# Two transformer layers with differential and forgetting attention and SwiGLU FFN

A Trainium2 kernel in Tile, and a series of changes to it. Each change is traced through the code, then its result is given.

The kernel runs two layers over 512 tokens; each holds an attention part with four differential and eight forgetting heads, then a SwiGLU feed-forward part. Operands are split into an F32R high part, copied by ScalarE, and a low part, subtracted by VectorE or GpSimd, and three matmuls accumulate each projection product in PSUM. In the attention part, `Plan` models engine clocks, latencies and slots, and `run` emits the ops in the order it works out, pinned with `tc.keep_in_program_order`. Data hazards are tracked from the access history of each tile in emission order, and pools with fixed `bufs` hand a tile its slot at its first write. PSUM is shared by tag "g" with four banks and tags "s" and "t" with two each.

## The inputs

The reference program's inputs, by name, type and shape:

~~~text
x: float32 [1, 512, 1024]
positions: int32 [1, 512]
attn_pre_g: float32 [2, 1024]
w_in: float32 [2, 1024, 3080]
forget_bias: float32 [2, 8]
lam_q1: float32 [2, 64]
lam_k1: float32 [2, 64]
lam_q2: float32 [2, 64]
lam_k2: float32 [2, 64]
diff_sub_g: float32 [2, 128]
w_out: float32 [2, 1024, 1024]
attn_post_g: float32 [2, 1024]
ffn_pre_g: float32 [2, 1024]
w_gate: float32 [2, 1024, 2816]
w_up: float32 [2, 1024, 2816]
w_down: float32 [2, 2816, 1024]
ffn_post_g: float32 [2, 1024]
~~~

## The kernel

This version passes the check below. Parts that the changes do not touch are left out, as marked.

~~~python
import itertools
import math
from contextlib import ExitStack, nullcontext
import numpy as np
import concourse.bass as bass
import concourse.tile as tile
from concourse import mybir
from concourse._compat import with_exitstack
F32 = mybir.dt.float32
F32R = mybir.dt.float32r
I32 = mybir.dt.int32
AF = mybir.ActivationFunctionType
ALU = mybir.AluOpType
P = 128
S = 512
NT = S // P
D = 1024
KT = D // P
DFF = 2816
FT = DFF // P
DEPTH = 2
HD = 64
NDIFF = 4
NFOX = 8
QA, KA, VA, QB, KB, VB = 0, 512, 1024, 1536, 2048, 2560
WCH = 1024
ROT = 16
TAIL = 4
WARM = 14
START = "g0 w0 x1 w1 x2 w2 x3 w3"
W_ENG = (0, 1, 0, 1, 1, 1, 1, 1)
SQE = "AV"
VA_C, VA_T = 4, 1
VAG1 = (0, 2, 4, 6)
KSPLIT = 4
WSTAGS = ("hl12", "hl13", "hl14", "hl15")
EPS = 1e-6
BIG = 1e30
MAGIC = 12582912.0
C_ID, C_M, C_F, NKEEP, C_U = 0, 128, 640, 641, 641
NCONST = 1153
PAIRED = [*range(8, 16), *range(8), *range(16, 32)]
FILL = "d0 d1 d2 v1 d3 f0 v0 f1 f2 f3"
NRAW, NW2, NRC = 2, 8, 2
MARGIN, PEX, T0 = 50.0, 20.0, 10000.0
FOX_STEPS, AHEAD_T, AHEAD_BIAS, AHEAD_SCORES = 6, 6, 3, 2
LAG_T, LAG_PV, LAG_SS = 1, 2, 3
FILLER, URGENT = 1e6, -100
LATENCY = dict(AA=153, VV=127, VA=128, AV=141, AG=159, GV=60, GA=75, VG=155, PA=200, PV=200, PG=200,
               VP=220, AP=220, GP=220)
class Op:
    def __init__(self, eng, dur, fn, deps, key, take, give, lat):
        self.eng, self.dur, self.fn, self.key, self.take, self.give, self.lat = eng, dur, fn, key, take, give, lat
        self.users, self.after, self.left, self.ready, self.end = [], [], 0, 0.0, None
        for d in deps:
            d.users.append(self)
            self.left += 1
class Plan:
    def __init__(self, slots, margin):
        self.free = {k: [0.0] * n for k, n in slots.items()}
        self.margin, self.ops, self.last = margin, [], {}
    def add(self, eng, dur, fn, deps=(), key=0.0, take=(), give=(), lat=0.0, order="", ready=0.0):
        o = Op(eng, dur, fn, deps, key, take, give, lat)
        o.ready = ready
        for x in order.split():
            if x in self.last:
                self.last[x].after.append(o)
                o.left += 1
            self.last[x] = o
        self.ops.append(o)
        return o
    def slots_at(self, o):
# ... lines 73 to 78 left out
        return t
    def run(self, pin, first):
        clock = dict.fromkeys("VAGQ", 0.0)
        clock["P"] = first
        cands = {e: [o for o in self.ops if o.eng == e and not o.left] for e in clock}
        todo = len(self.ops)
        while todo:
            best = None
# ... lines 87 to 123 left out
            if isinstance(ins, list):
                for x in ins:
                    pin(x())
            elif ins is not None:
                pin(ins)
def _two_pi_parts():
    x = 2.0 * math.pi
    c1 = math.floor(x * 2 ** 9) / 2 ** 9
    c2 = math.floor((x - c1) * 2 ** 21) / 2 ** 21
    c3 = float(np.float32(x - c1 - c2))
    return c1, c2, c3
def _constants():
    c = np.zeros((P, NCONST), np.float32)
    r = np.arange(P)
    c[:, C_ID:C_ID + P] = np.eye(P, dtype=np.float32)
# ... lines 139 to 148 left out
def hymba_block(ctx, tc, x_d, pos_d, apre_d, win_d, fb_d, lq1_d, lk1_d, lq2_d, lk2_d, dsg_d, wout_d, apost_d,
                fpre_d, wg_d, wu_d, wd_d, fpost_d, con_d, out_d):
    nc = tc.nc
    count = itertools.count()
    PE, V, A, G = nc.tensor, nc.vector, nc.scalar, nc.gpsimd
    cpool = ctx.enter_context(tc.tile_pool(name="cpool", bufs=1))
    wpool = ctx.enter_context(tc.tile_pool(name="wpool", bufs=3))
    gpool = ctx.enter_context(tc.tile_pool(name="gpool", bufs=2))
    tpool = ctx.enter_context(tc.tile_pool(name="tpool", bufs=NW2))
    spool = ctx.enter_context(tc.tile_pool(name="spool", bufs=6))
    dpool = ctx.enter_context(tc.tile_pool(name="dpool", bufs=1, space=bass.MemoryType.DRAM))
    psg = ctx.enter_context(tc.tile_pool(name="psg", bufs=4, space=bass.MemoryType.PSUM))
    psa = ctx.enter_context(tc.tile_pool(name="psa", bufs=2, space=bass.MemoryType.PSUM))
    def bank_g(name):
        return psg.tile([P, S], F32, name=name, tag="g")
    def bank_s(name):
        return psa.tile([P, S], F32, name=name, tag="s")
    def bank_t(name):
        return psa.tile([P, S], F32, name=name, tag="t")
    def half_tile(name, dt=F32):
        return tpool.tile([P, S], dt, name=name, tag="w2")
    pinned = [False]
    def mm(out, a, b, start, stop):
        ins = PE.matmul(out, a, b, start=start, stop=stop)
        if pinned[0]:
            tc.keep_in_program_order(ins)
    def transpose(out, a, idn):
        ins = PE.transpose(out, a, idn)
        if pinned[0]:
            tc.keep_in_program_order(ins)
    xs = cpool.tile([P, NT, D], F32, name="xs")
    hT_h = cpool.tile([P, KT, S], F32R, name="hT_h")
    hT_l = cpool.tile([P, KT, S], F32R, name="hT_l")
    con = cpool.tile([P, NKEEP], F32, name="con")
    upr = cpool.tile([P, S], F32R, name="upr")
    cosT = cpool.tile([P, S], F32, name="cosT")
    sinT = cpool.tile([P, S], F32, name="sinT")
    nhalf = cpool.tile([P, 1], F32, name="nhalf")
    epst = cpool.tile([P, 1], F32, name="epst")
    halfpi = cpool.tile([P, 1], F32, name="halfpi")
    nlam = cpool.tile([P, DEPTH], F32, name="nlam")
    fbb = cpool.tile([P, DEPTH, NFOX], F32, name="fbb")
    dsg = cpool.tile([P, DEPTH], F32, name="dsg")
    ident = con[:, C_ID:C_ID + P]
    mask = con[:, C_M:C_M + S]
    ones_r = upr[:, P:2 * P]
    def gain(src, l, name):
        t = gpool.tile([P, D], F32, name=name, tag="gain")
        tc.keep_in_program_order(nc.sync.dma_start(t, src[l].partition_broadcast(P)))
        return t
    xv = x_d.rearrange("b (t p) d -> p (b t) d", p=P)
    V.memset(cosT, 0.0)
    G.memset(nhalf, -0.5)
    G.memset(epst, EPS)
    G.memset(halfpi, math.pi / 2)
    def load_w(src, shape, name, eng=None, dst=None, raw=None):
        n = int(np.prod(shape[1:]))
        def t(tag, dt):
            w = wpool.tile([P, WCH], dt, name=f"{tag}_{name}", tag=tag)[:, :n]
            return w.rearrange("p (a b) -> p a b", a=shape[1])
        if raw is None:
            w = wpool.tile([P, WCH], F32, name=f"wr_{name}", tag="wr", bufs=NRAW)[:, :n]
            raw = w.rearrange("p (a b) -> p a b", a=shape[1])
        hi, lo = dst or (t("wh", F32R), t("wl", F32R))
        nc.sync.dma_start(raw, src)
        A.copy(hi, raw)
        (eng or V).tensor_sub(lo, raw, hi.bitcast(F32))
        return hi, lo
    def split(hi, lo, src):
        A.copy(hi, src)
        V.tensor_sub(lo, src, hi.bitcast(F32))
    CH = (slice(0, S), slice(S, D))
    def rstd_of(s2, name):
        r = spool.tile([P, 1], F32, name=f"r_{name}", tag="rstd")
        v = spool.tile([P, 1], F32, name=f"v_{name}", tag="rv")
        G.tensor_scalar(v, s2[:, 0:1], scalar1=s2[:, 1:2], scalar2=EPS, op0=ALU.add, op1=ALU.add)
        G.tensor_tensor(r, v, nhalf, op=ALU.pow)
        return r
    def square_sum(s2, z, src):
        junk = tpool.tile([P, S], F32, name=f"junk{next(count)}", tag="junk", bufs=1)
        A.activation(junk, src, AF.Square, scale=1.0 / 32.0, accum_out=s2[:, z:z + 1])
    def pre_norm(t, g, name):
        h = [half_tile(f"h_{name}{t}{z}") for z in range(2)]
        s2 = spool.tile([P, 2], F32, name=f"ss_{name}{t}", tag="ss")
        for z, c in enumerate(CH):
            square_sum(s2, z, xs[:, t, c])
        r = rstd_of(s2, f"{name}{t}")
        for z, c in enumerate(CH):
            V.scalar_tensor_tensor(h[z], xs[:, t, c], r, g[:, c], op0=ALU.mult, op1=ALU.mult)
        return h
    def pre_T(t, h, name, zs=(0, 1)):
        for z in zs:
            ps = (bank_s if z and name[0] == "a" else bank_t)(f"hp_{name}{t}{z}")
            for k in range(4):
                transpose(ps[:, k * P:(k + 1) * P], h[z][:, k * P:(k + 1) * P], ident)
            psv = ps.rearrange("p (k q) -> p k q", k=4)
            dst = (slice(None), slice(4 * z, 4 * z + 4), slice(t * P, (t + 1) * P))
            with tc.high_priority(100) if name[0] == "f" else nullcontext():
                split(hT_h[dst], hT_l[dst], psv)
    def first_half(t, b0, name):
        s2 = spool.tile([P, 2], F32, name=f"s2_{name}{t}", tag="ss2")
        square_sum(s2, 0, b0)
        return s2
    def post_norm(t, b0, b1, s2, g, name, y0=None, store=False):
        if y0 is None:
            y0 = half_tile(f"y0_{name}{t}")
            V.tensor_mul(y0, b0, g[:, CH[0]])
        square_sum(s2, 1, b1)
        y1 = half_tile(f"y1_{name}{t}")
        V.tensor_mul(y1, b1, g[:, CH[1]])
        r = rstd_of(s2, f"{name}{t}")
        for c, yc in zip(CH, (y0, y1)):
            V.scalar_tensor_tensor(xs[:, t, c], yc, r, xs[:, t, c], op0=ALU.mult, op1=ALU.add)
            if store:
                nc.sync.dma_start(out_d[t * P:(t + 1) * P, c], xs[:, t, c])
    def proj_T(src_w, col, name):
        wh, wl = load_w(src_w[:, col:col + P].rearrange("(k p) n -> p k n", p=P), [P, KT, P], name)
        ps = bank_g(f"pj_{name}")
        def part(c=slice(0, S), ks=range(KT)):
            for k in ks:
                mm(ps[:, c], wh[:, k], hT_h[:, k, c], k == 0, False)
                mm(ps[:, c], wh[:, k], hT_l[:, k, c], False, False)
                mm(ps[:, c], wl[:, k], hT_h[:, k, c], False, k == KT - 1)
        return ps, part
    wva = {}
    bva = {}
    def va(t, *cs):
        for c in cs:
            if c == 0:
                bva[t] = bank_g(f"va{next(count)}")
            tk = slice(t * P, (t + 1) * P)
            for k in (2 * c, 2 * c + 1):
                mm(bva[t], hT_h[:, k, tk], wva[k][0], k == 0, False)
                mm(bva[t], hT_h[:, k, tk], wva[k][1], False, False)
                mm(bva[t], hT_l[:, k, tk], wva[k][0], False, k == KT - 1)
    for l in range(DEPTH):
        win = win_d[l]
        with ExitStack() as actx:
            ap = actx.enter_context(tc.tile_pool(name=f"att{l}", bufs=1, reuse_waits="tile"))
            def rbuf(tag, dt, name):
                return ap.tile([P, S], dt, name=f"{name}_{l}", tag=tag, bufs=NRC if tag == "rc" else 1)
            def q_tile(nm):
                return ap.tile([P, 2, S], F32R, name=f"{nm}_{l}", tag="qs", bufs=2)
            def k_tile(nm):
                return ap.tile([P, 2, 2, S], F32R, name=f"{nm}_{l}", tag="ks", bufs=2)
            mixed_d = ap.tile([P, NDIFF, S], F32, name=f"mixd{l}", tag="v8", bufs=5)
            if l == 0:
                raw_v = ap.tile([P, NDIFF, S], F32, name=f"rawv{l}", tag="v8", bufs=5)
            vd_h = ap.tile([P, NT, S], F32R, name=f"vdh{l}", tag="v8", bufs=5)
            vd_l = ap.tile([P, NT, S], F32R, name=f"vdl{l}", tag="v8", bufs=5)
            HALF = (slice(0, HD), slice(HD, P))
            def dV(n):
                return 68 + 1.04 * n
            def dA(n):
                return 60 + 0.83 * n
            def dG(n):
                return 120 + 2.15 * n
            plan = Plan(dict(wr=NRAW, w=3, g=4, s=2, t=2, e=NW2, rc=NRC, rd=1, qs=2, ks=2, pt=2, v8=2), MARGIN)
            add = plan.add
            vd, tab = [], []
            def vd_split(t, deps, ready=0.0):
                a = add("A", dA(S), lambda: A.copy(vd_h[:, t], bva[t]), deps, key=-50, ready=ready)
                vd.append(add("V", dV(S), lambda: V.tensor_sub(vd_l[:, t], bva[t], vd_h[:, t].bitcast(F32)), [a],
                              key=-50, give=["g"]))
            def rstd_ops(s2, deps, key):
                r = spool.tile([P, 1], F32, name=f"r_s{next(count)}", tag="rstd")
                v = spool.tile([P, 1], F32, name=f"v_s{next(count)}", tag="rv")
                a = add("G", 262, lambda: G.tensor_scalar(v, s2[:, 0:1], scalar1=s2[:, 1:2], scalar2=EPS, op0=ALU.add,
                                                          op1=ALU.add), deps, key=key)
                return r, add("G", 462, lambda: G.tensor_tensor(r, v, nhalf, op=ALU.pow), [a], key=key, lat=80)
            def start():
                plan.free.update(g=[0.0] * 3, v8=[0.0], qs=[], ks=[])
                g0 = gpool.tile([P, D], F32, name="g_apre0", tag="gain")
                def dma(dst, src, n, order="ld"):
                    return add("Q", max(460, 1.43 * n), lambda: nc.sync.dma_start(dst, src), key=0, lat=2000,
                               order=order)
                xl = {0: [dma(xs[:, 0, c], xv[:, 0, c], S) for c in CH]}
                idd = dma(con[:, :P], con_d[:, :P], P)
                def w_load(c):
                    raw = (mixed_d, raw_v)[c // 2][:, 2 * (c % 2):2 * (c % 2) + 2]
                    if c == 0:
                        dst = q_tile("wva0h"), q_tile("wva0l")
                    elif c < 3:
                        w = k_tile(f"wva{c}")
                        dst = w[:, 0], w[:, 1]
                    else:
                        dst = [wpool.tile([P, WCH], F32R, name=f"{x}_va3", tag=x).rearrange("p (a b) -> p a b", a=2)
                               for x in ("wh", "wl")]
                    hi, lo = dst
                    d = dma(raw, win[2 * c * P:(2 * c + 2) * P, VA:VA + S].rearrange("(k p) n -> p k n", p=P), 2 * S)
                    ops = []
                    for k in range(2):
                        wva[2 * c + k] = hi[:, k], lo[:, k]
                        a = add("A", dA(S), lambda k=k: A.copy(hi[:, k], raw[:, k]), [d], key=-85 + c,
                                take=["w"] if c == 3 and k == 0 else [], order="hi w" if c == 3 and k == 0 else "")
                        E = "VG"[W_ENG[2 * c + k]]
                        ops += [a, add(E, {"V": dV, "G": dG}[E](S), lambda k=k, E={"V": V, "G": G}[E]: E.tensor_sub(
                            lo[:, k], raw[:, k], hi[:, k].bitcast(F32)), [a], key=-85 + c)]
                    return ops
                wl = {}
                for item in START.split():
                    z = int(item[1])
                    if item[0] == "g":
                        gd = dma(g0, apre_d[0].partition_broadcast(P), D)
                    elif item[0] == "x":
                        xl[z] = [dma(xs[:, z], xv[:, z], D)]
                    else:
                        wl[z] = w_load(z)
                zeros = cosT.bitcast(mybir.dt.bfloat16)
                warm = [add("P", 425, lambda: mm(bank_w, zeros[:, :P], zeros[:, :S], True, True), key=2e6)
                        for _ in range(WARM)]
                bank_w = bank_g("warm")
                add("P", 0, lambda: None, warm, key=2e6, give=["g"])
                hT = {}
                for t in range(NT):
                    key = -90 + t
                    s2 = spool.tile([P, 2], F32, name=f"ss_a0{t}", tag="ss")
                    st = {}
                    def sq(z, t=t, s2=s2, st=st):
                        def fn():
                            if SQ[z] == "A":
                                junk = tpool.tile([P, S], F32, name=f"junk{next(count)}", tag="junk", bufs=1)
                                return A.activation(junk, xs[:, t, CH[z]], AF.Square, scale=1.0 / 32.0,
                                                    accum_out=s2[:, z:z + 1])
                            st[z] = half_tile(f"h_a0{t}{z}")
                            x = xs[:, t, CH[z]]
                            return V.tensor_tensor_reduce(out=st[z], in0=x, in1=x, scale=1.0 / 1024.0, scalar=0.0,
                                                          op0=ALU.mult, op1=ALU.add, accum_out=s2[:, z:z + 1])
                        return fn
                    SQ = "AA" if t == 0 else SQE
                    q = []
                    for z in range(2):
                        d = [xl[t][z if t == 0 else 0]]
                        if SQ[z] == "A":
                            q.append(add("A", 580, sq(z), d, key=key))
                        else:
                            q.append(add("V", dV(S) + 10, sq(z), d, key=key, take=["e"]))
                    r, rd = rstd_ops(s2, q, key)
                    for z in range(2):
                        def norm(z=z, t=t, r=r, st=st):
                            if z not in st:
                                st[z] = half_tile(f"h_a0{t}{z}")
                            return V.scalar_tensor_tensor(st[z], xs[:, t, CH[z]], r, g0[:, CH[z]], op0=ALU.mult,
                                                          op1=ALU.mult)
                        def tr(z=z, t=t, st=st):
                            st["b", z] = ps = (bank_t, bank_s)[z](f"hp_a0{t}{z}")
                            for k in range(4):
                                transpose(ps[:, k * P:(k + 1) * P], st[z][:, k * P:(k + 1) * P], ident)
                        def hi(z=z, t=t, st=st):
                            psv = st["b", z].rearrange("p (k q) -> p k q", k=4)
                            return A.copy(hT_h[:, 4 * z:4 * z + 4, t * P:(t + 1) * P], psv)
                        def lo(z=z, t=t, st=st):
                            psv = st["b", z].rearrange("p (k q) -> p k q", k=4)
                            dst = slice(None), slice(4 * z, 4 * z + 4), slice(t * P, (t + 1) * P)
                            return V.tensor_sub(hT_l[dst], psv, hT_h[dst].bitcast(F32))
                        v = add("V", 663, norm, [rd, gd], key=key, take=["e"] if SQ[z] == "A" else [])
                        p = add("P", 436, tr, [v, idd], key=key, take=["ts"[z]], give=["e"])
                        a = add("A", dA(S), hi, [p], key=key)
                        hT[t, z] = [a, add("V", dV(S), lo, [a], key=key, give=["ts"[z]])]
                done = {}
                for t in range(NT):
                    for c in range(4):
# ... lines 411 to 418 left out
            def tables():
                key = -20
                x = {}
                def op(eng, dur, fn, deps, **kw):
                    return add(eng, dur, fn, deps, key=key, **kw)
                def get(name, dst, src, n, dt=F32):
                    def fn():
                        x[name] = half_tile(name, dt) if dst is None else dst
                        return nc.sync.dma_start(x[name], src)
                    return add("Q", 1.43 * n, fn, key=1, lat=2000, order="ld", take=["e"] if dst is None else [])
                dp = get("posi", None, pos_d[0].partition_broadcast(P), S, I32)
                dc = get("con", con[:, P:], con_d[:, P:NKEEP], S)
                du = get("tu", None, con_d[:, C_U:C_U + S], S)
                def ang():
                    x["a"], x["n"] = rbuf("rc", F32, "ang"), rbuf("rd", F32, "nn")
                    return V.tensor_copy(x["a"], x["posi"])
                v = op("V", 345, ang, [dp], take=["rc", "rd"], order="rc", give=["e"])
                v = op("V", 345, lambda: V.tensor_scalar_mul(x["a"], x["a"], con[:, C_F:C_F + 1]), [v, dc])
                for sc in (2.0 ** 22, 2.0 ** 11, 1.0):
                    v = op("V", 400, lambda sc=sc: V.tensor_scalar(
# ... lines 439 to 448 left out
                v = op("V", 663, lambda: V.scalar_tensor_tensor(x["n"], x["a"], -1.0, x["a"], op0=ALU.mult,
                                                                op1=ALU.max), [v], give=["rc"])
                c = op("A", 485, lambda: A.activation(cosT, x["n"], AF.Sin, bias=halfpi, scale=-1.0), [v, a],
                       give=["rd"])
                p = op("A", 1300, lambda: A.preload_act_table_set("natural_log_exp_and_others"), [c])
                tab.extend([p, a])
                tab.append(op("V", 340, lambda: V.tensor_copy(upr, x["tu"]), [du], give=["e"]))
                def loads():
                    x["lv"] = half_tile("lv").rearrange("p (l j d) -> p l j d", l=DEPTH, j=4)
                    r = []
                    for l in range(DEPTH):
                        for j, src in enumerate((lq1_d, lk1_d, lq2_d, lk2_d)):
                            r.append(lambda l=l, j=j, src=src: nc.sync.dma_start(x["lv"][:, l, j],
                                                                                 src[l].partition_broadcast(P)))
                        r.append(lambda l=l: nc.sync.dma_start(fbb[:, l], fb_d[l].partition_broadcast(P)))
                        r.append(lambda l=l: nc.sync.dma_start(dsg[:, l:l + 1],
                                                               dsg_d[l].rearrange("(p o) -> p o", o=1)))
                    return r
                d = add("Q", 6000, loads, key=1e4, lat=2000, take=["e"], ready=12000.0)
                ls = spool.tile([P, DEPTH, 2], F32, name="ls", tag="lam", bufs=1)
                def dots():
                    return [lambda l=l, j=j: V.tensor_tensor_reduce(
                        out=x["lv"][:, l, 2 * j], in0=x["lv"][:, l, 2 * j], in1=x["lv"][:, l, 2 * j + 1], scale=1.0,
                        scalar=0.0, op0=ALU.mult, op1=ALU.add, accum_out=ls[:, l, j:j + 1])
                        for l in range(DEPTH) for j in range(2)]
                v = op("V", 600, dots, [d], give=["e"])
                a = op("A", 80, lambda: A.activation(ls, ls, AF.Exp), [v, p])
                def lams():
                    r = []
                    for l in range(DEPTH):
                        init = 0.8 - 0.6 * math.exp(-0.3 * l)
                        r += [lambda l=l, init=init: V.scalar_tensor_tensor(
                                  nlam[:, l:l + 1], ls[:, l, 1:2], -init, ls[:, l, 0:1], op0=ALU.add,
                                  op1=ALU.subtract),
                              lambda l=l, init=init: V.tensor_scalar_mul(dsg[:, l:l + 1], dsg[:, l:l + 1],
                                                                         1.0 - init)]
                    return r
                tab.append(op("V", 300, lams, [a]))
            pinned[0] = True
            if l == 0:
                start()
                tables()
                first = 700
            else:
                tc.keep_in_program_order(A.preload_act_table_set("natural_log_exp_and_others"))
                plan.free["g"] = []
                first = T0
                for t in range(NT):
                    vd_split(t, [], T0 - 1300 * (NT - 1 - t) + 200)
            def load(src, shape, name, eng=G, dst=None, take=("w",)):
                n = int(np.prod(shape[1:]))
                box = {}
                def raw():
                    w = wpool.tile([P, WCH], F32, name=f"wr_{name}", tag="wr", bufs=NRAW)[:, :n]
                    box["raw"] = w.rearrange("p (a b) -> p a b", a=shape[1])
                    return nc.sync.dma_start(box["raw"], src)
                def hi():
                    if dst:
                        box["w"] = dst()
                    else:
                        w = [wpool.tile([P, WCH], F32R, name=f"{x}_{name}", tag=x)[:, :n] for x in ("wh", "wl")]
                        box["w"] = [x.rearrange("p (a b) -> p a b", a=shape[1]) for x in w]
                    return A.copy(box["w"][0], box["raw"])
                def lo():
                    h, lw = box["w"]
                    return eng.tensor_sub(lw, box["raw"], h.bitcast(F32))
                d = add("Q", 1.42 * n, raw, key=1e3, take=["wr"], lat=2000, order="ld")
                a = add("A", dA(n), hi, [d], key=URGENT, take=take, order=" ".join(["hi", *sorted(set(take))]))
                return box, add("G" if eng is G else "V", dG(n) if eng is G else dV(n), lo, [a], key=URGENT,
                                give=["wr"])
            last_fill, last_tile = [], []
# ... lines 520 to 529 left out
            def tile_chunk(kind, z, which):
# ... lines 531 to 535 left out
                def piece(k):
                    def fn():
                        if k == 0:
                            b["ps"] = bank_g(f"pj_{name}")
                        w = box["w"]
                        mm(b["ps"], w[0][:, k], hT_h[:, k], k == 0, False)
                        mm(b["ps"], w[0][:, k], hT_l[:, k], False, False)
                        mm(b["ps"], w[1][:, k], hT_h[:, k], False, k == KT - 1)
                    return fn
                last_tile[:] = fillers([(650, piece(k)) for k in range(KT)], [ready], take={0: ["g"]}, give=["w"])
# ... lines 546 to 548 left out
                def stack(src, deps, give, eng):
                    E = {"V": V, "G": G}[eng]
                    def hi(m):
                        def fn():
                            if m == 0:
                                b["x"] = (q_tile if which == "q" else k_tile)(f"{which}s{kind}{z}")
                            r = HALF[m]
                            return A.copy(b["x"][r, m] if which == "q" else b["x"][r, m, 0], src()[r])
                        return fn
                    def lo(m):
                        def fn():
                            r, o = HALF[m], HALF[1 - m]
                            x = b["x"]
                            if which == "q":
                                return E.tensor_sub(x[o, m], src()[r], x[r, m].bitcast(F32))
                            return E.tensor_sub(x[r, m, 1], src()[r], x[r, m, 0].bitcast(F32))
                        return fn
                    def dup(m):
                        return lambda: nc.sync.dma_start(b["x"][HALF[1 - m], m].bitcast(F32),
                                                         b["x"][HALF[m], m].bitcast(F32))
                    ends = []
                    for m in range(2):
                        a = add("A", dA(S), hi(m), deps, key=key, take=[] if m else [tag], order="" if m else tag)
                        d = dV(S) if eng == "V" else dG(S)
                        e = add(eng, d, lo(m), [a], key=key, give=give if m else [])
                        if which == "k":
# ... lines 575 to 580 left out
                def t1():
                    b["t1"] = rbuf("rc", F32, f"t1{name}")
                    return V.tensor_mul(b["t1"], b["ps"], cosT)
                def pair():
                    b["t2"] = rbuf("rd", F32, f"t2{name}")
                    return V.stream_shuffle(b["t2"], b["ps"], PAIRED)
                def t2():
                    return V.tensor_mul(b["t2"], b["t2"], sinT)
                def t3():
                    return G.tensor_add(b["t1"], b["t1"], b["t2"])
                v1 = add("V", dV(S), t1, [done] + tab, key=key, take=["rc"], order="rc")
                v2 = add("V", dV(S), pair, [v1], key=key, take=["rd"], give=["g"])
                v3 = add("V", dV(S), t2, [v2], key=key)
# ... lines 594 to 596 left out
            c_dram = dpool.tile([NFOX, S], F32, name=f"cdram{l}", tag="cdram")
            cqn = ap.tile([P, NT, NFOX], F32, name=f"cqn{l}", tag="cqn")
            lg = ap.tile([P, NT, NFOX], F32, name=f"lg{l}", tag="lg")
            def v_chunks(z, w, step, col):
# ... lines 601 to 603 left out
                def bank(t):
                    return b["b"][t][:, :w] if z else b["b"][t // 2][:, t % 2 * w:(t % 2 + 1) * w]
                def piece(box, kc, t, kk):
                    def fn():
                        if kc == 0 and kk == 0 and t % (NT // nb) == 0:
                            b.setdefault("b", []).append(bank_g(f"vb{z}{l}{t}"))
                        k, tk = kc + kk, slice(t * P, (t + 1) * P)
                        wt = box["w"]
                        mm(bank(t), hT_h[:, k, tk], wt[0][:, kk], k == 0 and bool(z or t % 2 == 0), False)
                        mm(bank(t), hT_h[:, k, tk], wt[1][:, kk], False, False)
                        mm(bank(t), hT_l[:, k, tk], wt[0][:, kk], False, k == KT - 1 and bool(z or t % 2))
                    return fn
# ... lines 616 to 621 left out
                def logit(t):
                    return lambda: V.tensor_add(lg[:, t], b["b"][t][:, 256:256 + NFOX], fbb[:, l])
                def src(t):
                    return bank(t)[:, :256].rearrange("p (h d) -> p h d", d=HD)
                def hi(t):
                    def fn():
                        if t == 0:
                            vf[z] = ap.tile([P, NT, NFOX // 2, 2, HD], F32R, name=f"vf{l}{z}", tag="v8", bufs=5)
                        return A.copy(vf[z][:, t, :, 0], src(t))
                    return fn
                def lo(t):
                    return lambda: V.tensor_sub(vf[z][:, t, :, 1], src(t), vf[z][:, t, :, 0].bitcast(F32))
# ... lines 634 to 643 left out
            def forget_sums(deps, key):
                lg2 = lg.rearrange("p t h -> p (t h)")
                az, u, ln = (ap.tile([P, NT * NFOX], F32, name=f"{x}{l}", tag=x) for x in ("az", "u", "ln"))
                lf_h, lf_l = (ap.tile([P, NT, NFOX], F32R, name=f"{x}{l}", tag=x) for x in ("lfh", "lfl"))
# ... lines 648 to 663 left out
                def sums():
                    b["pc"] = pc = bank_t(f"pc{l}")
                    for t in range(NT):
                        mm(pc[:NFOX, t * P:], lf_h[:, t], upr[:, :S - t * P], t == 0, False)
                        mm(pc[:NFOX, t * P:], lf_l[:, t], upr[:, :S - t * P], False, t == NT - 1)
                def copy():
                    b["cT"] = tpool.tile([P, S], F32, name=f"cT{l}", tag="junk", bufs=1)[:NFOX]
                    return V.tensor_copy(b["cT"], b["pc"][:NFOX])
                def per_token():
                    b["pq"] = bank_t(f"pq{l}")
                    for t in range(NT):
                        transpose(b["pq"][:, t * NFOX:(t + 1) * NFOX], b["cT"][:, t * P:(t + 1) * P],
                                  con[:NFOX, C_ID:C_ID + NFOX])
# ... lines 677 to 684 left out
            def score(kind, h, i, m, n_key, bias=None, pair=None):
# ... lines 686 to 692 left out
                def mms():
                    b["s"] = bank_s(f"s{name}")
                    q, ks = qb["x"][:, half, i * P:n], kb["x"]
                    mm(b["s"][:, :n], q, ks[:, half, 0, :n], True, False)
                    mm(b["s"][:, :n], q, ks[:, half, 1, :n], False, True)
                def top():
# ... lines 699 to 702 left out
                    b["m"] = spool.tile([P, 1], F32, name=f"m{name}", tag="m")
                    return V.tensor_tensor_reduce(out=b["e"][:, :n], in0=b["s"][:, :n], in1=addend, scale=-0.125,
                                                  scalar=3.0e38, op0=ALU.add, op1=ALU.min, accum_out=b["m"])
                def expo():
                    if pair is None:
                        b["l"] = spool.tile([P, 1], F32, name=f"l{name}", tag="ls")
                    else:
                        if m == 0:
                            pair["l"] = spool.tile([P, 2], F32, name=f"l{name}", tag="ls2")
# ... lines 712 to 722 left out
            def probs(kind, h, i, e_of, deps, key):
# ... lines 724 to 727 left out
                def tr():
                    if i == 0:
                        hd["pt"] = [ap.tile([P, 10 * P], F32R, name=f"pt{x}{name}", tag=f"pt{x}", bufs=2)
# ... lines 731 to 735 left out
                def views():
                    v = [(slice(2 * i * P, (3 * i + 1) * P), slice(0, n))]
                    if i == 3:
                        v = [(slice(P, 2 * P), slice(0, P)), (slice(7 * P, 10 * P), slice(P, n))]
                    return v
                def hi(x):
                    return lambda: A.copy(hd["pt"][0][:, views()[x][0]], b["t"][:, views()[x][1]])
                def lo(x):
                    d, s = views()[x]
                    return lambda: V.tensor_sub(hd["pt"][1][:, d], b["t"][:, s], hd["pt"][0][:, d].bitcast(F32))
# ... lines 746 to 752 left out
            def pt_cols(pt, j):
                if j == 3:
                    return pt[:, P:2 * P]
                v = pt.rearrange("p (b q) -> p b q", q=P)
                return v[:, 2 * j:10:3]
# ... lines 758 to 765 left out
                    def rl(l2=l2, b=b):
                        b["r"] = l2["l"]
                        return V.reciprocal(b["r"], b["r"])
                    def scale(x=x, b=b, n=n):
                        e = x[1][0]["e"][:, :n]
                        return G.tensor_scalar(e, e, scalar1=b["r"][:, 1:2], scalar2=nlam[:, l:l + 1], op0=ALU.mult,
                                               op1=ALU.mult)
                    def comb(x=x, b=b, n=n):
                        e0, e1 = (y[0]["e"][:, :n] for y in x)
                        return V.scalar_tensor_tensor(e0, e0, b["r"][:, 0:1], e1, op0=ALU.mult, op1=ALU.add)
# ... lines 776 to 790 left out
                def sq():
                    b["nrm"] = half_tile(f"nrm{l}{h}")
                    return A.activation(b["nrm"], b["po"], AF.Square)
                def sh():
                    return A.copy(hd["pt"][0][:, :S], b["nrm"])
                def sl():
                    return V.tensor_sub(hd["pt"][1][:, :S], b["nrm"], hd["pt"][0][:, :S].bitcast(F32))
                def ss():
                    b["ss"] = bank_s(f"ss{l}{h}")
                    mm(b["ss"], ones_r, hd["pt"][0][:, :S], True, False)
                    mm(b["ss"], ones_r, hd["pt"][1][:, :S], False, True)
# ... lines 802 to 815 left out
            def fox_head(hh, n0):
                hd = heads.setdefault(("f", hh), {"T": []})
                cb = {}
                def cb_load():
                    cb["x"] = rbuf("rc", F32, f"cb{hh}")
                    return nc.sync.dma_start(cb["x"], c_dram[hh].partition_broadcast(P))
                cbd = add("Q", 730, cb_load, [st["c"]], key=n0 - 6, take=["rc"], lat=2000, order="rc")
                for i in range(NT):
# ... lines 824 to 839 left out
                    def inv(b=b):
                        return V.reciprocal(b["l"], b["l"])
                    def norm(b=b, n=n):
                        return V.tensor_scalar_mul(b["e"][:, :n], b["e"][:, :n], b["l"])
                    v = add("V", 75, inv, [a], key=nk)
# ... lines 845 to 858 left out
                def dst():
                    if "mixf" not in st:
                        st["mixf"] = ap.tile([P, NDIFF, S], F32, name=f"mixf{l}", tag="v8", bufs=5)
                    return st["mixf"][HALF[hh % 2], hh // 2]
# ... lines 863 to 868 left out
            def conv(k, key):
                def src():
                    return mixed_d[:, k] if k < NDIFF else st["mixf"][:, k - NDIFF]
                a = add("A", dA(S), lambda: A.copy(hT_h[:, k], src()), mixed[k] + [last_tile[k]], key=key)
                eng, E, d = ("G", G, dG(S)) if k < NDIFF else ("V", V, dV(S))
                return add(eng, d, lambda: E.tensor_sub(hT_l[:, k], src(), hT_h[:, k].bitcast(F32)), [a], key=key,
                           give=["v8"] if k == NDIFF - 1 else [])
            o0, wo0, wo1, o1 = [], [], [], []
            def o0_mms(w, k, kk, t):
                tk = slice(t * P, (t + 1) * P)
                mm(o0[t], hT_h[:, k, tk], w[0][:, kk], k == 0, False)
                mm(o0[t], hT_h[:, k, tk], w[1][:, kk], False, False)
                mm(o0[t], hT_l[:, k, tk], w[0][:, kk], False, k == KT - 1)
# ... lines 882 to 895 left out
                def piece(t, kk):
                    def fn():
                        if kc == 0 and kk == 0:
                            o0.append(bank_g(f"o0{l}{t}"))
                        o0_mms(box["w"], kc + kk, kk, t)
                    return fn
                fillers([(650, piece(t, kk)) for t in range(NT) for kk in range(2)], [ready] + cv,
                        take={2 * t: ["g"] for t in range(NT)} if kc == 0 else {}, give=["w"])
            def o1_chunks():
                ends = {}
                def place(z, c):
                    def fn():
                        if c == 0:
                            hi = ap.tile([P, NT, S], F32R, name=f"wo1h{l}{z}", tag="v8", bufs=5)
                            if z:
                                lo = k_tile(f"wo1l{z}").rearrange("p a b n -> p (a b) n")
                            else:
                                lo = ap.tile([P, NT, S], F32R, name=f"wo1l{l}{z}", tag="v8", bufs=5)
                            wo1.append((hi, lo))
                        hi, lo = wo1[z]
                        return hi[:, 2 * c:2 * c + 2], lo[:, 2 * c:2 * c + 2]
# ... lines 917 to 928 left out
                        def fn(t=t, k=k):
                            if k == 0:
                                o1.append(bank_s(f"o1{l}{t}"))
                            o1_mms(t, k, k + 1)
# ... lines 933 to 954 left out
            def o0_last(t):
                for k in (6, 7):
                    o0_mms(wo0[0]["w"], k, k - 6, t)
# ... lines 958 to 960 left out
            def o_norm(t):
                post_norm(t, o0[t], o1[t], s2s[t], g_apost, f"ap{l}")
                hs[t] = pre_norm(t, g_fpre, f"f{l}")
# ... lines 964 to 985 left out
        with ExitStack() as fctx:
            hp = fctx.enter_context(tc.tile_pool(name=f"ffn{l}", bufs=1, reuse_waits="tile"))
            hid = []
            def gate(f):
                return proj_T(wg_d[l], f * P, f"g{l}{f}")
            def up(f):
                return proj_T(wu_d[l], f * P, f"u{l}{f}")
            def swiglu(f, pg, pu):
# ... lines 994 to 996 left out
                hh_ = hp.tile([P, S], F32R, name=f"hh{l}{f}", tag=f"hh{f}")
                hl_ = hp.tile([P, S], F32R, name=f"hl{l}{f}", tag=f"hl{f}")
# ... lines 999 to 1028 left out
            def down_w(half, f, tags=None):
# ... lines 1030 to 1032 left out
                raw = wpool.tile([P, WCH], F32, name=f"wr_d{l}{half}{f}", tag="wr", bufs=NRAW)
                raw = raw.rearrange("p (a b) -> p a b", a=2)
                nc.sync.dma_start(raw, src)
                w = [[hp.tile([P, S], F32R, name=f"w{tag}{l}{f}", tag=tag) for tag in tags[2 * x:2 * x + 2]]
# ... lines 1037 to 1040 left out
            def down_mm(bank, w, f, t):
                tk = slice(t * P, (t + 1) * P)
                for kk in range(2):
                    mm(bank, hid[f + kk][0][:, tk], w[0][kk], f + kk == 0, False)
                    mm(bank, hid[f + kk][0][:, tk], w[1][kk], False, False)
                    mm(bank, hid[f + kk][1][:, tk], w[0][kk], False, f + kk == FT - 1)
# ... lines 1047 to 1058 left out
            y0 = [hp.tile([P, S], F32, name=f"y0{l}{t}", tag=f"hh{12 + t}") for t in range(NT)]
            for t in range(NT):
                V.tensor_mul(y0[t], d0[t], g_fpost[:, CH[0]])
            if l + 1 < DEPTH:
                for k in range(KT):
                    raw = hp.tile([P, S], F32, name=f"vraw{l}{k}", tag=f"h{'hl'[k % 2]}{8 + k // 2}")
                    hi = hp.tile([P, S], F32R, name=f"wvh{l}{k}", tag=f"hh{k}")
                    lo = hp.tile([P, S], F32R, name=f"wvl{l}{k}", tag=f"hl{k}")
# ... lines 1067 to 1096 left out
_INS = ["x", "positions", "attn_pre_g", "w_in", "forget_bias", "lam_q1", "lam_k1", "lam_q2", "lam_k2", "diff_sub_g",
        "w_out", "attn_post_g", "ffn_pre_g", "w_gate", "w_up", "w_down", "ffn_post_g"]
def kernel(**inputs):
# ... lines 1100 to 1103 left out
    for name in _INS + ["constants"]:
        a = _constants() if name == "constants" else np.ascontiguousarray(inputs[name])
        arrays[f"in_{name}_dram"] = a
        args.append(nc.dram_tensor(f"in_{name}_dram", a.shape, mybir.dt.from_np(a.dtype), kind="ExternalInput").ap())
    args.append(nc.dram_tensor("out_0_dram", (S, D), F32, kind="ExternalOutput").ap())
# ... lines 1109 to 1113 left out
~~~

## The check

Each version is built for the chip and then run in the instruction-level simulator with its race detector on. The run must end, and the outputs must be finite and agree with the reference within bounds. A version can fail by a data race (a PSUM bank conflict among them), a semaphore race, a deadlock, NaN or inf, wrong values, a read of memory that it has not written, or a refusal by the build. The simulator fills memory that was never written with NaN and refuses most reads of bytes that still belong to an earlier tile. Tile gives a tile its slot at its first write; tiles of one tag take their slots in the order in which the code first writes them, while other ready work may be reordered; a deadlock over slots is found when the kernel is built.

## Change 1, to the kernel above

~~~diff
--- before.py
+++ after.py
@@ -1,6 +1,6 @@
 import itertools
 import math
-from contextlib import ExitStack, nullcontext
+from contextlib import ExitStack
 import numpy as np
 import concourse.bass as bass
 import concourse.tile as tile
@@ -28,7 +28,7 @@
 TAIL = 4
 WARM = 14
 START = "g0 w0 x1 w1 x2 w2 x3 w3"
-W_ENG = (0, 1, 0, 1, 1, 1, 1, 1)
+W_ENG = (0, 1, 1, 1, 1, 1, 1, 1)
 SQE = "AV"
 VA_C, VA_T = 4, 1
 VAG1 = (0, 2, 4, 6)
@@ -243,8 +243,7 @@
                 transpose(ps[:, k * P:(k + 1) * P], h[z][:, k * P:(k + 1) * P], ident)
             psv = ps.rearrange("p (k q) -> p k q", k=4)
             dst = (slice(None), slice(4 * z, 4 * z + 4), slice(t * P, (t + 1) * P))
-            with tc.high_priority(100) if name[0] == "f" else nullcontext():
-                split(hT_h[dst], hT_l[dst], psv)
+            split(hT_h[dst], hT_l[dst], psv)
     def first_half(t, b0, name):
         s2 = spool.tile([P, 2], F32, name=f"s2_{name}{t}", tag="ss2")
         square_sum(s2, 0, b0)
@@ -342,7 +341,7 @@
                         a = add("A", dA(S), lambda k=k: A.copy(hi[:, k], raw[:, k]), [d], key=-85 + c,
                                 take=["w"] if c == 3 and k == 0 else [], order="hi w" if c == 3 and k == 0 else "")
                         E = "VG"[W_ENG[2 * c + k]]
-                        ops += [a, add(E, {"V": dV, "G": dG}[E](S), lambda k=k, E={"V": V, "G": G}[E]: E.tensor_sub(
+                        ops += [a, add(E, dV(S) if E == "V" else dG(S), lambda k=k, E=E: {"V": V, "G": G}[E].tensor_sub(
                             lo[:, k], raw[:, k], hi[:, k].bitcast(F32)), [a], key=-85 + c)]
                     return ops
                 wl = {}
@@ -480,8 +479,7 @@
                         r += [lambda l=l, init=init: V.scalar_tensor_tensor(
                                   nlam[:, l:l + 1], ls[:, l, 1:2], -init, ls[:, l, 0:1], op0=ALU.add,
                                   op1=ALU.subtract),
-                              lambda l=l, init=init: V.tensor_scalar_mul(dsg[:, l:l + 1], dsg[:, l:l + 1],
-                                                                         1.0 - init)]
+                              lambda l=l, init=init: V.tensor_scalar_mul(dsg[:, l:l + 1], dsg[:, l:l + 1], 1.0 - init)]
                     return r
                 tab.append(op("V", 300, lams, [a]))
             pinned[0] = True
~~~

The change gives one more of the `wva` low-part subtractions to GpSimd through `W_ENG`, looks the engine up inside the lambda, and drops `tc.high_priority(100)` around the `split` in `pre_T`. Two things are to be checked: whether each `lo` subtraction runs on its planned engine with only SBUF operands, and whether the FFN `split` calls still free their `bank_t` slots without a circular wait.

`W_ENG` now holds 1 at index 2, so for `c=1`, `k=0` the pick `"VG"[W_ENG[2 * c + k]]` is `"G"`; only index 0 stays on VectorE. The lambda binds `k=k, E=E` when it is made, and `add(E, ...)` receives the same letter, so plan and instruction agree. The operands are `raw` from `mixed_d` or `raw_v`, and `hi` and `lo` from `q_tile`, `k_tile` or `wpool`, all in pools without `space=`, hence in SBUF. The Trainium skill, page "PSUM — Partial Sum Buffer", bars GpSimd from PSUM, and no operand lies there. The dependency `[a]` puts the subtraction behind the copy that writes `hi`.

For an "f" name, `pre_T` uses one `bank_t` tile for each `z` in `zs`, and `psa` has two slots of tag "t". Each bank gets four transposes, then `A.copy(hi, src)` and `V.tensor_sub(lo, src, hi.bitcast(F32))`. Both read only their own bank and `hi`; neither needs a later bank. Priority chooses among ready instructions and adds or removes no edge, so every bank is still released and no circle forms.

Verdict: it passes the check.

Result: the version passed the check.

## Change 2, on top of change 1

~~~diff
--- before.py
+++ after.py
@@ -27,7 +27,7 @@
 ROT = 16
 TAIL = 4
 WARM = 14
-START = "g0 w0 x1 w1 x2 w2 x3 w3"
+START = "w0 x1 w1 x2 w2 x3 w3"
 W_ENG = (0, 1, 1, 1, 1, 1, 1, 1)
 SQE = "AV"
 VA_C, VA_T = 4, 1
@@ -186,6 +186,7 @@
     nhalf = cpool.tile([P, 1], F32, name="nhalf")
     epst = cpool.tile([P, 1], F32, name="epst")
     halfpi = cpool.tile([P, 1], F32, name="halfpi")
+    one_r = cpool.tile([1, P], F32, name="one_r")
     nlam = cpool.tile([P, DEPTH], F32, name="nlam")
     fbb = cpool.tile([P, DEPTH, NFOX], F32, name="fbb")
     dsg = cpool.tile([P, DEPTH], F32, name="dsg")
@@ -199,6 +200,7 @@
     xv = x_d.rearrange("b (t p) d -> p (b t) d", p=P)
     V.memset(cosT, 0.0)
     G.memset(nhalf, -0.5)
+    G.memset(one_r, 1.0)
     G.memset(epst, EPS)
     G.memset(halfpi, math.pi / 2)
     def load_w(src, shape, name, eng=None, dst=None, raw=None):
@@ -318,10 +320,13 @@
             def start():
                 plan.free.update(g=[0.0] * 3, v8=[0.0], qs=[], ks=[])
                 g0 = gpool.tile([P, D], F32, name="g_apre0", tag="gain")
+                b = {}
                 def dma(dst, src, n, order="ld"):
                     return add("Q", max(460, 1.43 * n), lambda: nc.sync.dma_start(dst, src), key=0, lat=2000,
                                order=order)
                 xl = {0: [dma(xs[:, 0, c], xv[:, 0, c], S) for c in CH]}
+                grow = gpool.tile([1, D], F32, name="g_row", tag="gain")
+                gd = dma(grow, apre_d[0].rearrange("(o n) -> o n", o=1), 0)
                 idd = dma(con[:, :P], con_d[:, :P], P)
                 def w_load(c):
                     raw = (mixed_d, raw_v)[c // 2][:, 2 * (c % 2):2 * (c % 2) + 2]
@@ -347,12 +352,19 @@
                 wl = {}
                 for item in START.split():
                     z = int(item[1])
-                    if item[0] == "g":
-                        gd = dma(g0, apre_d[0].partition_broadcast(P), D)
-                    elif item[0] == "x":
+                    if item[0] == "x":
                         xl[z] = [dma(xs[:, z], xv[:, z], D)]
                     else:
                         wl[z] = w_load(z)
+                def g_mm(z):
+                    def fn():
+                        b[z] = (bank_t, bank_s)[z](f"gb{z}")
+                        mm(b[z], one_r, grow[:, CH[z]], True, True)
+                    return fn
+                gc = []
+                for z in range(2):
+                    p = add("P", 860, g_mm(z), [gd], key=-99, take=["ts"[z]])
+                    gc.append(add("A", dA(S), lambda z=z: A.copy(g0[:, CH[z]], b[z]), [p], key=-70, give=["ts"[z]]))
                 zeros = cosT.bitcast(mybir.dt.bfloat16)
                 warm = [add("P", 425, lambda: mm(bank_w, zeros[:, :P], zeros[:, :S], True, True), key=2e6)
                         for _ in range(WARM)]
@@ -400,7 +412,7 @@
                             psv = st["b", z].rearrange("p (k q) -> p k q", k=4)
                             dst = slice(None), slice(4 * z, 4 * z + 4), slice(t * P, (t + 1) * P)
                             return V.tensor_sub(hT_l[dst], psv, hT_h[dst].bitcast(F32))
-                        v = add("V", 663, norm, [rd, gd], key=key, take=["e"] if SQ[z] == "A" else [])
+                        v = add("V", 663, norm, [rd, gc[z]], key=key, take=["e"] if SQ[z] == "A" else [])
                         p = add("P", 436, tr, [v, idd], key=key, take=["ts"[z]], give=["e"])
                         a = add("A", dA(S), hi, [p], key=key)
                         hT[t, z] = [a, add("V", dV(S), lo, [a], key=key, give=["ts"[z]])]
@@ -479,7 +491,8 @@
                         r += [lambda l=l, init=init: V.scalar_tensor_tensor(
                                   nlam[:, l:l + 1], ls[:, l, 1:2], -init, ls[:, l, 0:1], op0=ALU.add,
                                   op1=ALU.subtract),
-                              lambda l=l, init=init: V.tensor_scalar_mul(dsg[:, l:l + 1], dsg[:, l:l + 1], 1.0 - init)]
+                              lambda l=l, init=init: V.tensor_scalar_mul(dsg[:, l:l + 1], dsg[:, l:l + 1],
+                                                                         1.0 - init)]
                     return r
                 tab.append(op("V", 300, lams, [a]))
             pinned[0] = True
~~~

The change loads the first gain as one row `grow`, spreads it over the partitions by a matmul with `one_r`, and copies the banks into `g0`. Two things are to be checked: whether `grow`, `g0` and later gains get the two "gain" slots without a circular wait, and whether every `norm` is emitted after the `A.copy` that fills its half of `g0`.

`gpool` has `bufs=2`, and a slot goes to a tile at its first write. `grow` is first written by the load `gd`; `g_mm(z)` depends on `[gd]`, and the copy into `g0` depends on `[p]`. So `grow` takes one slot and `g0` the other, and neither waits for the other's release. `grow` has two readers, the gain matmuls; `g0` has eight, one `norm` for each of four `t` and two `z`. None of these reads a later gain, so a gain such as `g_fpre` waits only for work that ends by itself.

The matmul takes `one_r`, 128 ones on one partition, and 512 columns of `grow`, both F32, with start set, so all 128 rows of one 2 KiB bank receive the gain. Bank and plan letter agree through `"ts"[z]`. `norm` lists `[rd, gc[z]]`; each listed op raises `left`, and `cands` admits only ops with `not o.left`. Every `norm` is therefore emitted behind the copy of its own half, and the tracked read-after-write makes it wait for that copy to complete.

Verdict: it passes the check.

Result: the version passed the check.

## Change 3, on top of change 2

~~~diff
--- before.py
+++ after.py
@@ -412,7 +412,7 @@
                             psv = st["b", z].rearrange("p (k q) -> p k q", k=4)
                             dst = slice(None), slice(4 * z, 4 * z + 4), slice(t * P, (t + 1) * P)
                             return V.tensor_sub(hT_l[dst], psv, hT_h[dst].bitcast(F32))
-                        v = add("V", 663, norm, [rd, gc[z]], key=key, take=["e"] if SQ[z] == "A" else [])
+                        v = add("V", 663, norm, [rd, gd], key=key, take=["e"] if SQ[z] == "A" else [])
                         p = add("P", 436, tr, [v, idd], key=key, take=["ts"[z]], give=["e"])
                         a = add("A", dA(S), hi, [p], key=key)
                         hT[t, z] = [a, add("V", dV(S), lo, [a], key=key, give=["ts"[z]])]
@@ -491,15 +491,14 @@
                         r += [lambda l=l, init=init: V.scalar_tensor_tensor(
                                   nlam[:, l:l + 1], ls[:, l, 1:2], -init, ls[:, l, 0:1], op0=ALU.add,
                                   op1=ALU.subtract),
-                              lambda l=l, init=init: V.tensor_scalar_mul(dsg[:, l:l + 1], dsg[:, l:l + 1],
-                                                                         1.0 - init)]
+                              lambda l=l, init=init: V.tensor_scalar_mul(dsg[:, l:l + 1], dsg[:, l:l + 1], 1.0 - init)]
                     return r
                 tab.append(op("V", 300, lams, [a]))
             pinned[0] = True
             if l == 0:
                 start()
                 tables()
-                first = 700
+                first = 1300
             else:
                 tc.keep_in_program_order(A.preload_act_table_set("natural_log_exp_and_others"))
                 plan.free["g"] = []
~~~

The change makes `norm` depend in the plan on `gd`, the load of `grow`, in place of `gc[z]`, and sets `first` to 1300 for layer 0. Two things are to be checked: whether each half of `g0` is written by its `A.copy` before the emitted `norm` reads it, and whether the gain matmuls and the `tr` transposes take their `bank_t` and `bank_s` slots in a satisfiable order.

`norm` now lists `[rd, gd]`, and the copies `gc[z]` that write `g0` also descend from `gd`; no edge joins the two. By the printed costs, the two `xl[0]` loads take 732 each and `gd` 460, with `lat=2000`: the second half of `xs[:, 0]` lands at 3464 and `grow` at 3924. Its square (580) ends at 4044; `AG=159`, 262, 462, `lat=80` and `GV=60` make `rd` usable at 5067. The two `norm` ops of `t=0`, 663 each, start on VectorE at 5067 and 5730. The two gain matmuls, 860 each, share TensorE, so the second, `z=1` if they run as added, ends no earlier than 5644, and with `PA=200` its copy `gc[1]` starts no earlier than 5844. The `norm` for `z=1` has the earlier planned start and is emitted first.

The banks are satisfiable: `g_mm(z)` takes one of two "t" or "s" slots, its copy returns it, and `lo` returns each `tr` bank. Hazards follow emission order, so the late copy of `g0[:, CH[1]]` is merely held behind that read. `V.scalar_tensor_tensor` multiplies by a half of `g0` that nothing has written, on a chip as well.

Verdict: it reads memory that it has not written, or goes out of bounds.

Result: the version read memory that it had not written, or went out of bounds.

~~~text
RuntimeError: Attempt to read data for sbuf tensor g_apre0_104 (id: 24) accessed memory that's uninitialized
~~~
